# Sample-token depthwise convolution in the head loop as one windowed product and one reduction per channel tile

A Trainium2 kernel in raw Bass, reviewed for correctness before it was run.

## The reference

~~~python
import jax, jax.numpy as jnp
from jax import lax
import numpy as np
D_MODEL = 1024
BATCH = 1
SEQ = 512
DEPTH = 1
DEC_BATCH = 8
DEC_SEQ = 4
PAST_LEN = 4096
PAGE_SIZE = 128
D_CONV = D_MODEL
CONV_WIDTH = 31
CONV_BUF = CONV_WIDTH - 1
M_HEADS = 4
D_M = 2 * D_MODEL
DV = D_M // M_HEADS
DK = DV // 2
D_QK = M_HEADS * DK
D_FF = 4 * D_MODEL
CHUNK = 128
EPS = 1e-6
FGATE_BIAS_INIT = 3.0
IN_SIZES = (D_CONV, D_CONV, D_QK, D_QK, D_M, D_M, M_HEADS, M_HEADS, D_MODEL, D_MODEL)
D_IN = sum(IN_SIZES)
kernel_name = "conformer_mlstm_gated_hybrid_step"
def rmsnorm(x, g):
    xf = x.astype(jnp.float32)
    y = xf * lax.rsqrt(jnp.mean(xf * xf, axis=-1, keepdims=True) + EPS)
    return (y * g.astype(jnp.float32)).astype(x.dtype)
def layernorm(x, g, b):
    xf = x.astype(jnp.float32)
    mu = jnp.mean(xf, axis=-1, keepdims=True)
    xc = xf - mu
    y = xc * lax.rsqrt(jnp.mean(xc * xc, axis=-1, keepdims=True) + EPS)
    return (y * g.astype(jnp.float32) + b.astype(jnp.float32)).astype(x.dtype)
def split_in(proj):
    idx = []
    acc = 0
    for s in IN_SIZES[:-1]:
        acc += s
        idx.append(acc)
    return jnp.split(proj, idx, axis=-1)
def mlstm_scan(q, k, v, ig, lf, C0, n0, m0):
    B, T = q.shape[0], q.shape[1]
    L = min(CHUNK, T)
    NC = T // L
    mask = jnp.tril(jnp.ones((L, L), dtype=bool))
    def chunks(a):
        return jnp.moveaxis(a.reshape((B, NC, L) + a.shape[2:]), 1, 0)
    def step(carry, xs):
        C, n, m = carry
        qc, kc, vc, ic, fc = xs
        b = jnp.cumsum(fc, axis=1)
        D = b[:, :, None, :] - b[:, None, :, :] + ic[:, None, :, :]
        D = jnp.where(mask[None, :, :, None], D, -jnp.inf)
        inter = b + m[:, None, :]
        m_t = jnp.maximum(inter, jnp.max(D, axis=2))
        w_intra = jnp.exp(D - m_t[:, :, None, :])
        w_inter = jnp.exp(inter - m_t)
        s = jnp.einsum('bthk,bshk->btsh', qc, kc) * w_intra
        num = jnp.einsum('btsh,bshv->bthv', s, vc) + w_inter[..., None] * jnp.einsum('bhvk,bthk->bthv', C, qc)
        den = jnp.sum(s, axis=2) + w_inter * jnp.einsum('bhk,bthk->bth', n, qc)
        h = num / jnp.maximum(jnp.abs(den), jnp.exp(-m_t))[..., None]
        bL = b[:, -1]
        dL = bL[:, None, :] - b + ic
        m_new = jnp.maximum(bL + m, jnp.max(dL, axis=1))
        wk = jnp.exp(dL - m_new[:, None, :])
        dec = jnp.exp(bL + m - m_new)
        C_new = dec[..., None, None] * C + jnp.einsum('bsh,bshv,bshk->bhvk', wk, vc, kc)
        n_new = dec[..., None] * n + jnp.einsum('bsh,bshk->bhk', wk, kc)
        return (C_new, n_new, m_new), h
    (C, n, m), h = lax.scan(step, (C0, n0, m0),
                            (chunks(q), chunks(k), chunks(v), chunks(ig), chunks(lf)))
    h = jnp.moveaxis(h, 0, 1).reshape(B, T, M_HEADS, DV)
    return h, C, n, m
def trunk_layer(x, conv_buf, C0, n0, m0, g_pre_mix, w_in, b_in, w_dw, b_dw, g_cln, b_cln,
                w_conv_out, g_mh, w_m_out, w_o, g_post_mix, g_pre_ff, w_ff1, b_ff1, w_ff2, b_ff2,
                g_post_ff):
    B, T, _ = x.shape
    f32 = jnp.float32
    h = rmsnorm(x, g_pre_mix)
    proj = jnp.einsum('btd,de->bte', h, w_in) + b_in
    u_a, u_g, q, k, v, o, ig, fg, gate_conv, gate_m = split_in(proj)
    u = u_a * jax.nn.sigmoid(u_g)
    full = jnp.concatenate([conv_buf.astype(u.dtype), u], axis=1)
    c = lax.conv_general_dilated(full, w_dw[:, None, :], window_strides=(1,), padding='VALID',
                                 dimension_numbers=('NWC', 'WIO', 'NWC'),
                                 feature_group_count=D_CONV) + b_dw
    c = jax.nn.silu(layernorm(c, g_cln, b_cln))
    y_conv = jnp.einsum('btc,cd->btd', c, w_conv_out)
    new_buf = full[:, -CONV_BUF:]
    qh = q.reshape(B, T, M_HEADS, DK).astype(f32) * (DK ** -0.5)
    kh = k.reshape(B, T, M_HEADS, DK).astype(f32)
    vh = v.reshape(B, T, M_HEADS, DV).astype(f32)
    hm, C, n, m = mlstm_scan(qh, kh, vh, ig.astype(f32), jax.nn.log_sigmoid(fg.astype(f32)),
                             C0.astype(f32), n0.astype(f32), m0.astype(f32))
    hm = hm * lax.rsqrt(jnp.mean(hm * hm, axis=-1, keepdims=True) + EPS) \
        * g_mh.reshape(M_HEADS, DV).astype(f32)
    hm = hm.reshape(B, T, D_M).astype(x.dtype) * jax.nn.sigmoid(o)
    y_m = jnp.einsum('btm,md->btd', hm, w_m_out)
    mix = jax.nn.sigmoid(gate_conv) * y_conv + jax.nn.sigmoid(gate_m) * y_m
    x = x + rmsnorm(jnp.einsum('btd,de->bte', mix, w_o), g_post_mix)
    hf = rmsnorm(x, g_pre_ff)
    ff = jnp.einsum('btf,fd->btd', jnp.square(jax.nn.relu(jnp.einsum('btd,df->btf', hf, w_ff1) + b_ff1)), w_ff2) + b_ff2
    x = x + rmsnorm(ff, g_post_ff)
    return x, new_buf, C, n, m
def setup_inputs(seed: int = 0) -> dict:
    key = jax.random.key(seed)
    ks = jax.random.split(key, 32)
    nrm = jax.random.normal
    f32 = jnp.float32
    x_prompt = nrm(ks[0], (BATCH, SEQ, D_MODEL), f32)
    x_sample = nrm(ks[1], (DEC_BATCH, DEC_SEQ, D_MODEL), f32)
    state_conv = nrm(ks[2], (DEPTH, DEC_BATCH, CONV_BUF, D_CONV), f32)
    state_C = 0.1 * nrm(ks[3], (DEPTH, DEC_BATCH, M_HEADS, DV, DK), f32)
    state_n = 0.5 * nrm(ks[4], (DEPTH, DEC_BATCH, M_HEADS, DK), f32)
    state_m = nrm(ks[5], (DEPTH, DEC_BATCH, M_HEADS), f32)
    def gain(k, n):
        return 1.0 + 0.05 * nrm(k, (DEPTH, n), f32)
    f_start = sum(IN_SIZES[:7])
    b_in = 0.02 * nrm(ks[8], (DEPTH, D_IN), f32)
    b_in = b_in.at[:, f_start:f_start + M_HEADS].add(FGATE_BIAS_INIT)
    return {
        "x_prompt": x_prompt,
        "x_sample": x_sample,
        "state_conv": state_conv,
        "state_C": state_C,
        "state_n": state_n,
        "state_m": state_m,
        "g_pre_mix": gain(ks[6], D_MODEL),
        "w_in": nrm(ks[7], (DEPTH, D_MODEL, D_IN), f32) * D_MODEL ** -0.5,
        "b_in": b_in,
        "w_dw": nrm(ks[9], (DEPTH, CONV_WIDTH, D_CONV), f32) * CONV_WIDTH ** -0.5,
        "b_dw": 0.02 * nrm(ks[10], (DEPTH, D_CONV), f32),
        "g_cln": gain(ks[11], D_CONV),
        "b_cln": 0.02 * nrm(ks[12], (DEPTH, D_CONV), f32),
        "w_conv_out": nrm(ks[13], (DEPTH, D_CONV, D_MODEL), f32) * D_CONV ** -0.5,
        "g_mh": gain(ks[14], D_M),
        "w_m_out": nrm(ks[15], (DEPTH, D_M, D_MODEL), f32) * D_M ** -0.5,
        "w_o": nrm(ks[16], (DEPTH, D_MODEL, D_MODEL), f32) * D_MODEL ** -0.5,
        "g_post_mix": gain(ks[17], D_MODEL),
        "g_pre_ff": gain(ks[18], D_MODEL),
        "w_ff1": nrm(ks[19], (DEPTH, D_MODEL, D_FF), f32) * D_MODEL ** -0.5,
        "b_ff1": 0.02 * nrm(ks[20], (DEPTH, D_FF), f32),
        "w_ff2": nrm(ks[21], (DEPTH, D_FF, D_MODEL), f32) * D_FF ** -0.5,
        "b_ff2": 0.02 * nrm(ks[22], (DEPTH, D_MODEL), f32),
        "g_post_ff": gain(ks[23], D_MODEL),
    }
def reference(x_prompt, x_sample, state_conv, state_C, state_n, state_m,
              g_pre_mix, w_in, b_in, w_dw, b_dw, g_cln, b_cln, w_conv_out, g_mh, w_m_out,
              w_o, g_post_mix, g_pre_ff, w_ff1, b_ff1, w_ff2, b_ff2, g_post_ff):
    f32 = jnp.float32
    Bp = x_prompt.shape[0]
    yp, ys = x_prompt, x_sample
    cp_l, Cp_l, np_l, mp_l = [], [], [], []
    cs_l, Cs_l, ns_l, ms_l = [], [], [], []
    for d in range(DEPTH):
        prm = (g_pre_mix[d], w_in[d], b_in[d], w_dw[d], b_dw[d], g_cln[d], b_cln[d],
               w_conv_out[d], g_mh[d], w_m_out[d], w_o[d], g_post_mix[d], g_pre_ff[d],
               w_ff1[d], b_ff1[d], w_ff2[d], b_ff2[d], g_post_ff[d])
        buf0 = jnp.zeros((Bp, CONV_BUF, D_CONV), x_prompt.dtype)
        C0 = jnp.zeros((Bp, M_HEADS, DV, DK), f32)
        n0 = jnp.zeros((Bp, M_HEADS, DK), f32)
        m0 = jnp.zeros((Bp, M_HEADS), f32)
        yp, bp, Cp, npn, mp = trunk_layer(yp, buf0, C0, n0, m0, *prm)
        cp_l.append(bp); Cp_l.append(Cp); np_l.append(npn); mp_l.append(mp)
        ys, bs, Cs, nsn, ms = trunk_layer(ys, state_conv[d], state_C[d], state_n[d], state_m[d], *prm)
        cs_l.append(bs.astype(state_conv.dtype)); Cs_l.append(Cs.astype(state_C.dtype))
        ns_l.append(nsn.astype(state_n.dtype)); ms_l.append(ms.astype(state_m.dtype))
    return (yp, ys,
            jnp.stack(cp_l), jnp.stack(Cp_l), jnp.stack(np_l), jnp.stack(mp_l),
            jnp.stack(cs_l), jnp.stack(Cs_l), jnp.stack(ns_l), jnp.stack(ms_l))
_drawn_inputs = setup_inputs
def setup_inputs(seed=0):
    import zlib
    import numpy as np
    out = dict(_drawn_inputs(seed))
    spreads = {}
    factors = {'b_cln': 5.042, 'b_ff1': 4.228, 'b_ff2': 6.01}
    for name, (base, spread) in spreads.items():
        noise = np.random.default_rng([zlib.crc32(name.encode()), seed]).standard_normal(out[name].shape)
        drawn = base * np.exp(spread * noise) if base else spread * noise
        out[name] = __import__('jax').numpy.asarray(drawn.astype(out[name].dtype))
    for name, factor in factors.items():
        out[name] = (out[name] * factor).astype(out[name].dtype)
    return out
~~~

## The kernel before

This version passed the check below.

Parts that the change does not touch are left out, as marked.

~~~python
import concourse.bass as bass
from concourse import mybir
from contextlib import ExitStack
P = 128
D_MODEL = 1024
KT = D_MODEL // P
SEQ = 512
DEC_B, DEC_T = 8, 4
NS = DEC_B * DEC_T
TT = SEQ + NS
HALF = TT // 2
WIDTH = 31
HIST = WIDTH - 1
SROW = HIST + DEC_T
UCOLS = HIST + SEQ + DEC_B * SROW
HEADS = 4
DV, DK = 512, 256
VT, QT = DV // P, DK // P
ST = SEQ // P
EPS = 1e-6
RING = 4
C_RING = 4
HID = 16
PERHEAD = 2 * QT + 2 * VT
C_GLU = 0
C_HEAD = C_GLU + 2 * KT
C_GATE = C_HEAD + HEADS * PERHEAD
C_CONV = C_GATE + 2 * KT
C_MEM = C_CONV + KT
C_OUT = C_MEM + 2 * KT
C_FF = C_OUT + KT
PERHALF = HID + 2 * KT
N_CHUNKS = C_FF + 2 * PERHALF
USES = ["q0", "q1", "k0", "k1", "v0", "kts", "v1", "v2", "v3", "v4",
        "o0", "cu0", "cu1", "o1", "cu2", "cu3", "o2", "cu4", "cu5", "o3", "cu6", "cu7",
        "pv0", "pv1", "pv2", "pv3", "cc01", "cc23"]
USES_HEAD = len(USES) // 2
BY_CHUNK = {"q0": 0, "q1": 1, "k0": 2, "k1": 3, "v4": 7, "o0": 8, "o1": 9, "o2": 10, "o3": 11}
BY_SLOT = [[n for n in USES[s::2] if n not in BY_CHUNK] for s in range(2)]
S_HEAD = KT
S_GATE = S_HEAD + HEADS * USES_HEAD
S_CONV = S_GATE + KT
S_MEM = S_CONV + KT // 2
S_OUT = S_MEM + KT // 2
S_FF = S_OUT + KT // 2
S_HALF = HID // 2 + KT // 2
COLS = {}
_at = 0
for _name, _n in (("b_ug", 8), ("b_ua", 8), ("b_q", 8), ("b_k", 8), ("b_o", 16), ("b_gc", 8), ("b_gm", 8),
                  ("b_dw", 8), ("g_cln", 8), ("b_cln", 8), ("g_pre_mix", 8), ("g_mh", 16), ("g_post_mix", 8),
                  ("g_pre_ff", 8), ("b_ff1", 32), ("b_ff2", 8), ("g_post_ff", 8)):
    COLS[_name] = _at
    _at += _n
N_COLS = _at
R_NEGM, R_M, R_WINTER, R_WK, R_DEC = 0, TT, 2 * TT, 2 * TT + NS, 2 * TT + 2 * NS
N_ROW = R_DEC + DEC_B
PT_AT = [0, 512, 896, 1152, 1280]
N_PT = 1280 + NS
ST_AT = [(0, 0), (1, 0), (2, 0), (1, 384), (2, 256)]
V_TAPS = [(5, 8), (8, 11), (11, 13), (13, 15)]
C_TAPS = [(17, 19), (19, 19), (19, 21), (21, 22), (22, 24), (24, 25), (25, 26), (26, 27)]
DVE_PER_HEAD = 146
class Steps:
    def __init__(self):
        self.n, self.off = 0, 0
    def loop(self, i, per):
        self.start, self.per, self.off = self.n, per, i * per
    def leave(self, turns):
        assert self.n - self.start == self.per, (self.n - self.start, self.per)
        self.n, self.off = self.start + self.per * turns, 0
    def add(self):
        self.n += 1
        return self.off + self.n
def hybrid_layer(nc, xT, wstream, w_gates, cols, b_gates, b_v, w_dw, hist, c_in, n_in, m_in,
                 yT, conv_p, conv_s, c_p, n_p, m_p, c_s, n_s, m_s):
    f32, f32r = mybir.dt.float32, mybir.dt.float32r
    ALU = mybir.AluOpType
    ACT = mybir.ActivationFunctionType
    X = mybir.AxisListType.X
    rows_dram = nc.dram_tensor("head_rows", (HEADS, N_ROW), f32, kind="Internal").ap()
    ctx = ExitStack()
    with ctx:
        cursor = [4224]
        def at(name, shape, dt, where=None):
            size = 4
            for n in shape[1:]:
                size *= n
            size = (size + 31) // 32 * 32
            where_ = cursor[0] if where is None else where
            t = nc.alloc_sbuf_tensor_at(name, shape, dt, offset=where_)
            if where is None:
                cursor[0] += size
            assert max(cursor[0], where_ + size) <= 229344, (name, cursor[0])
            return t
        wraw = at("wraw", [P, 2, KT, P], f32)
        whi = at("whi", [P, RING, KT, P], f32r)
        wlo = at("wlo", [P, RING, KT, P], f32r)
        col = at("col", [P, N_COLS], f32)
        wdw = at("wdw", [P, KT, WIDTH], f32)
        ones = at("ones", [P, P], f32)
        ident = at("ident", [P, P], f32)
        causal = at("causal", [P, P], f32)
        causal_s = at("causal_s", [NS, DEC_B, DEC_T], f32)
        own = at("own", [NS, DEC_B], f32)
        nold = at("nold", [P, HEADS, QT, DEC_B], f32)
# ... lines 106 to 111 left out
        mcol = at("mcol", [NS, HEADS], f32)
        asmp = at("asmp", [P, KT, 2, NS], f32r, cursor[0])
        rst = at("rst", [P, TT], f32)
        xa0 = cursor[0]
        ahi = at("ahi", [P, KT, TT], f32r)
        alo = at("alo", [P, KT, TT], f32r)
        mhi = at("mhi", [P, 2 * KT, TT], f32r, xa0)
        hm0 = cursor[0]
        hm = at("hm", [P, 2 * KT, TT], f32)
        mlo = at("mlo", [P, 2 * KT, TT], f32r, hm0)
        x0 = at("x0", [P, KT, TT], f32, hm0)
        g0 = hm0 + KT * TT * 4
        wg = at("wg", [P, KT, 36], f32, g0)
        wghi = at("wghi", [P, KT, 36], f32r, g0 + KT * 36 * 4)
        wglo = at("wglo", [P, KT, 36], f32r, g0 + 2 * KT * 36 * 4)
        hidhi = at("hidhi", [P, HID, TT], f32r, hm0)
        u0 = cursor[0]
        u = at("u", [P, KT, UCOLS], f32)
        y = at("y", [P, KT, TT], f32, u0)
        tmp0 = cursor[0]
        vtok = at("vtok", [P, ST + 1, DV], f32)
        pt = at("pt", [P, N_PT], f32)
        kw = at("kw", [P, ST, DK], f32)
        hs0 = cursor[0]
        hs = at("hs", [NS, DV], f32)
        kwh = at("kwh", [NS, DK], f32r, hs0)
        kwl = at("kwl", [NS, DK], f32, hs0 + DK * 4)
        qT = at("qT", [P, QT, TT], f32)
        kT = at("kT", [P, QT, TT], f32)
        hb = at("hb", [P, N_ROW], f32)
        wkp = at("wkp", [P, ST], f32)
        bv = at("bv", [P, DV], f32, cursor[0])
        hr = at("hr", [P, 2, SEQ], f32)
        sg = at("sg", [P, TT], f32, cursor[0])
        sqh = at("sqh", [P, 2, SEQ], f32)
        sqacc = at("sqacc", [P, SEQ], f32)
        rden = at("rden", [P, SEQ], f32)
        qm = at("qm", [P, QT, DEC_B * 36], f32)
        qn = at("qn", [P, QT, NS], f32)
        kn = at("kn", [P, QT, NS], f32)
        nd = at("nd", [P, QT, DEC_B], f32)
        kr = at("kr", [P, QT, DEC_B], f32)
        kws = at("kws", [NS, DK], f32, cursor[0])
        hsq = at("hsq", [NS, DV], f32, cursor[0])
        cst = at("cst", [P, VT, DK], f32, cursor[0])
        kst = at("kst", [96, DEC_B, DK], f32r)
        vst = at("vst", [96, DV], f32r)
        sst = at("sst", [NS, 8], f32)
        accp = at("accp", [P, 2, SEQ], f32)
        accs = at("accs", [P, 2, NS], f32)
        crg = at("crg", [P, C_RING, QT, DV], f32)
        rw = tmp0
        row = {}
        for name in ("ig", "fg", "ex", "B", "a", "M", "one"):
            row[name] = at("row_" + name, [HEADS, TT], f32, rw)
            rw += TT * 4
        rout = at("rout", [HEADS, N_ROW], f32, rw)
        rw += N_ROW * 4
        m0 = at("m0", [HEADS, DEC_B], f32, rw)
        bg = at("bg", [36, 1], f32, rw + 32)
        assert rw + 64 <= hs0 + DV * 4
        late = tmp0
        bhi = at("bhi", [P, KT, TT], f32r, late)
# ... lines 175 to 185 left out
        psum = [ctx.enter_context(nc.psum_tensor(f"product{s}", [P, 2, 512], f32)) for s in range(2)]
        side = ctx.enter_context(nc.psum_tensor("side", [P, 4, 512], f32))
        def tok(ap):
            return ap.rearrange("p (a n) -> p a n", a=2)
        def sem(name):
            return ctx.enter_context(nc.semaphore(name))
# ... lines 192 to 201 left out
        drained = [sem(f"drained{s}") for s in range(2)]
        pool_step, dve_step, ex_ready = sem("pool_step"), sem("dve_step"), sem("ex_ready")
        sq_ready, sq_added, stat_ready = sem("sq_ready"), sem("sq_added"), sem("stat_ready")
        ms_ready, root_ready, table_in = sem("ms_ready"), sem("root_ready"), sem("table_in")
# ... lines 206 to 243 left out
        def apart(eng):
            eng.nop(nofuse=True)
        def halves(ap):
            return ap.rearrange("p a (s n) -> p (a s) n", s=2)
        def slot(s):
            return psum[s][:, :, 0:HALF]
        @block.sync
        def _(sp):
# ... lines 252 to 258 left out
            for s in range(2):
                sp.dma_start(wraw[:, s, :, :], wstream[s, :, :, :]).then_inc(raw_in[s], 16)
            sp.dma_start(wdw[:, :, :], w_dw).then_inc(const_in, 16)
            sp.dma_start(nold[:, :, :, :], n_in).then_inc(const_in, 16)
            def load(first, last):
                with sp.Fori(first, last) as i:
                    for s in range(2):
                        sp.wait_ge(lo_done, 2 * i + (s - 1))
                        sp.dma_start(wraw[:, s, :, :],
                                     stream[bass.ds(i, 1), s, :, :, :].rearrange("a p k m -> p (a k) m")).then_inc(raw_in[s], 16)
            load(1, (C_OUT + 4) // 2)
            sp.wait_ge(mixed, KT)
# ... lines 271 to 282 left out
        def _(pool):
# ... lines 284 to 288 left out
            pool.memset(own[:, :], 1.0).then_inc(pool_step, 1)
            pool.memset(u[:, :, 0:HIST], 0.0).then_inc(pool_step, 1)
            pool.memset(qm[:, :, :], 0.0).then_inc(pool_step, 1)
            pool.memset(row["one"][:, :], 1.0).then_inc(pool_step, 1)
# ... lines 293 to 297 left out
            pool.affine_select(out=causal_s[:, :, :], in_=causal_s[:, :, :], compare_op=ALU.is_ge, fill=-1e30, base=0,
                               pattern=[[DEC_T, DEC_B], [1, DEC_T]], channel_multiplier=-1).then_inc(pool_step, 1)
            pool.wait_ge(pool_step, 12)
            pool.affine_select(out=causal_s[:, :, :], in_=causal_s[:, :, :], compare_op=ALU.is_ge, fill=-1e30, base=0,
                               pattern=[[-DEC_T, DEC_B], [0, DEC_T]], channel_multiplier=1).then_inc(pool_step, 1)
            pool.affine_select(out=own[:, :], in_=own[:, :], compare_op=ALU.is_ge, fill=0.0, base=0,
                               pattern=[[-DEC_T, DEC_B]], channel_multiplier=1).then_inc(pool_step, 1)
            pool.wait_ge(pool_step, 14)
            pool.affine_select(out=own[:, :], in_=own[:, :], compare_op=ALU.is_ge, fill=0.0, base=DEC_T - 1,
                               pattern=[[DEC_T, DEC_B]], channel_multiplier=-1).then_inc(pool_step, 1)
            for ct in range(KT):
                dst = u[:, ct, HIST + SEQ:].rearrange("p (b r) -> p b r", r=SROW)[:, :, 0:HIST]
# ... lines 310 to 317 left out
            def rows_load(h):
                pool.dma_start(hb[:, :], rows_dram[bass.ds(h, 1), :].broadcast_to([P, N_ROW])).then_inc(hb_in, 16)
            def bias_load(h):
                pool.dma_start(bv[:, :], b_v[bass.ds(h, 1), :].broadcast_to([P, DV])).then_inc(bv_in, 16)
            def state_load(h, b):
                s = b % C_RING
                pool.dma_start(crg[:, s, :, :], c_in5[bass.ds(h, 1), b, :, :, :].rearrange("a p k v -> p (a k) v")).then_inc(c_loaded[s], 16)
            def state_saved(h, b):
                pool.wait_ge(c_saved[b % C_RING], 16 * (DEC_B // C_RING) * h + 16 * (b // C_RING + 1))
            def states(h):
                for b in range(DEC_B):
                    wait_drained(pool, h, f"cu{b}")
                    apart(pool)
                    s = b % C_RING
                    pool.dma_start(c_s5[bass.ds(h, 1), b, :, :, :].rearrange("a p k v -> p (a k) v"), crg[:, s, :, :]).then_inc(c_saved[s], 16)
                    if 1 <= b and b - 1 + C_RING < DEC_B:
                        state_saved(h, b - 1)
                        state_load(h, b - 1 + C_RING)
            def prompt_state(h):
                for name in ("cc01", "cc23"):
                    wait_drained(pool, h, name)
                apart(pool)
                pool.dma_start(c_p[bass.ds(h, 1), :, :, :].rearrange("a v p k -> p (a v) k"), cst[:, :, :]).then_inc(cst_saved, 16)
            rows_load(0)
            bias_load(0)
# ... lines 343 to 347 left out
            for ct in range(KT):
                pool.dma_start(conv_p[:, ct, :], u[:, ct, SEQ:SEQ + HIST]).then_inc(conv_saved, 16)
                src = u[:, ct, HIST + SEQ:].rearrange("p (b r) -> p b r", r=SROW)[:, :, DEC_T:SROW]
                pool.dma_start(conv_s[:, ct, :, :], src).then_inc(conv_saved, 16)
            with pool.Fori(0, HEADS - 1) as h:
                states(h)
# ... lines 354 to 376 left out
        def _(act):
            def hi(i, per, k):
# ... lines 379 to 381 left out
                act.activation(whi[:, k % RING, :, :], wraw[:, k % 2, :, :], ACT.Copy).then_inc(hi_done, 1)
            def squares(n, src, k, depth=2):
                if not isinstance(n, int) or n >= depth:
                    act.wait_ge(sq_added, n - (depth - 1))
                if not isinstance(n, int):
                    apart(act)
                act.activation(fr[:, k:k + 1, :], src, ACT.Square).then_inc(sq_ready, 1)
            def root(n, sums, count):
                if n > 1:
# ... lines 391 to 443 left out
            with act.Fori(0, HEADS) as h:
                def use(name):
                    return wait_filled(act, h, name)
                def was_drained(name):
                    wait_drained(act, h, name)
# ... lines 449 to 457 left out
                for s in range(ST - 1):
                    act.activation(pt[:, PT_AT[s] + P:PT_AT[s] + SEQ - P * s], hb[:, R_NEGM + P * (s + 1):R_NEGM + SEQ],
                                   ACT.Exp, bias=acol[:, s, bass.ds(h, 1)]).then_inc(w_ready, 1)
                split(5)
                s = use("k0")
# ... lines 463 to 469 left out
                for s in range(ST):
                    d = pt[:, PT_AT[s]:PT_AT[s] + P]
                    act.activation(d, d, ACT.Exp, bias=acol[:, s, bass.ds(h, 1)]).then_inc(w_ready, 1)
                d = pt[0:NS, PT_AT[ST]:N_PT]
                act.activation(d, d, ACT.Exp, bias=acol[0:NS, ST, bass.ds(h, 1)]).then_inc(w_ready, 1)
                was_drained("kts")
                act.activation(kwh[:, :], kws[:, :], ACT.Copy).then_inc(kh_ready, 1)
# ... lines 477 to 516 left out
                act.wait_ge(np_ready, h + 1)
                act.activation(npn[:, bass.ds(h, 1), :], side[:, 2:3, P:P + QT], ACT.Copy).then_inc(np_used, 1)
                for half in range(2):
                    s = use(("cc01", "cc23")[half])
# ... lines 521 to 612 left out
        def _(dve):
            V = nc.vector
            st = Steps()
            def mark(ins):
                ins.then_inc(dve_step, 1)
                return st.add()
            def lo(i, per, k):
                dve.wait_ge(hi_done, per * i + (k + 1))
                V.tensor_tensor(wlo[:, k % RING, :, :], wraw[:, k % 2, :, :], whi[:, k % RING, :, :].bitcast(f32),
                                ALU.subtract).then_inc(lo_done, 1)
            def add_square(n, k, base=None):
                dve.wait_ge(sq_ready, n + 1)
                if base is None:
                    dve.wait_ge(sq_added, n)
                V.tensor_tensor(sqs[:, :], sqs[:, :], fr[:, k, :], ALU.add).then_inc(sq_added, 1)
            rst3 = rst[:, :].rearrange("p (a t) -> p a t", a=1)
            def operands(m, src, gain, dst_hi, dst_lo, between=()):
                def make(j):
                    if j >= 2:
# ... lines 632 to 650 left out
            def glu(i):
                for k in range(4):
                    lo(i, 4, k + 3)
                    if k % 2 == 1:
# ... lines 655 to 659 left out
                        V.scalar_tensor_tensor(tile(u, j, HIST + HALF, SEQ - HALF), psum[1][:, 1:2, 0:SEQ - HALF], c("b_ua", j),
                                               sg[:, HALF:SEQ].rearrange("p (a t) -> p a t", a=1), ALU.add, ALU.mult).then_inc(u_done, 1)
                        new = tile(u, j, HIST + SEQ, DEC_B * SROW).rearrange("p a (b r) -> p (a b) r", r=SROW)[:, :, HIST:SROW]
                        V.scalar_tensor_tensor(new, psum[1][:, 1, SEQ - HALF:HALF].rearrange("p (b t) -> p b t", t=DEC_T),
                                               c("b_ua", j), sg[:, SEQ:TT].rearrange("p (b t) -> p b t", t=DEC_T),
                                               ALU.add, ALU.mult).then_inc(drained[1], 1)
            glu(0)
# ... lines 667 to 669 left out
            r2 = lambda name: row[name][:, :].rearrange("p (a n) -> p a n", a=2)
            n = mark(V.tensor_scalar(r2("fg"), side[32:36, 0:2, 0:HALF], bg[32:36, :], None, ALU.add))
            dve.wait_ge(dve_step, n)
            V.scalar_tensor_tensor(row["ex"][:, :], row["fg"][:, :], -1.0, row["fg"][:, :], ALU.mult, ALU.min).then_inc(fx_ready, 1)
            ig = mark(V.tensor_scalar(r2("ig"), side[0:4, 0:2, 0:HALF], bg[0:4, :], None, ALU.add))
            dve.wait_ge(ln_ready, 1)
            lf = mark(V.scalar_tensor_tensor(row["fg"][:, :], row["fg"][:, :], 0.0, row["ex"][:, :], ALU.min, ALU.subtract))
            dve.wait_ge(dve_step, lf)
            mark(V.tensor_tensor_scan(row["B"][:, 0:SEQ], row["one"][:, 0:SEQ], row["fg"][:, 0:SEQ], 0.0, ALU.mult, ALU.add))
            seq = lambda name: row[name][:, SEQ:TT].rearrange("h (b t) -> h b t", t=DEC_T)
            n = mark(V.tensor_copy(seq("B")[:, :, 0], seq("fg")[:, :, 0]))
            for t in range(1, DEC_T):
                dve.wait_ge(dve_step, n)
                n = mark(V.tensor_tensor(seq("B")[:, :, t], seq("B")[:, :, t - 1], seq("fg")[:, :, t], ALU.add))
            dve.wait_ge(dve_step, n)
            n = mark(V.tensor_tensor(row["a"][:, :], row["ig"][:, :], row["B"][:, :], ALU.subtract))
            dve.wait_ge(dve_step, n)
            mark(V.tensor_tensor_scan(row["M"][:, 0:SEQ], row["a"][:, 0:SEQ], row["a"][:, 0:SEQ], 0.0, ALU.max, ALU.max))
            n = mark(V.tensor_tensor(seq("M")[:, :, 0], seq("a")[:, :, 0], m0[:, :], ALU.max))
            for t in range(1, DEC_T):
                dve.wait_ge(dve_step, n)
                n = mark(V.tensor_tensor(seq("M")[:, :, t], seq("M")[:, :, t - 1], seq("a")[:, :, t], ALU.max))
            dve.wait_ge(dve_step, n)
            mark(V.tensor_tensor(rout[:, R_M:R_M + TT], row["B"][:, :], row["M"][:, :], ALU.add))
            mark(V.tensor_scalar(rout[:, R_NEGM:R_NEGM + TT], row["M"][:, :], -1.0, None, ALU.mult))
            last = seq("M")[:, :, DEC_T - 1]
            V.tensor_tensor(rout[:, R_WINTER:R_WK].rearrange("h (b t) -> h b t", t=DEC_T),
                            m0[:, :].rearrange("h (b a) -> h b a", a=1).broadcast_to([HEADS, DEC_B, DEC_T]), seq("M"),
                            ALU.subtract).then_inc(rex_ready, 1)
            V.tensor_tensor(rout[:, R_WK:R_DEC].rearrange("h (b t) -> h b t", t=DEC_T), seq("a"),
                            seq("M")[:, :, DEC_T - 1:DEC_T].broadcast_to([HEADS, DEC_B, DEC_T]), ALU.subtract).then_inc(rex_ready, 1)
            V.tensor_tensor(rout[:, R_DEC:N_ROW], m0[:, :], last, ALU.subtract).then_inc(rex_ready, 1)
            dve.wait_ge(rex_done, 1)
            dve.wait_ge(dve_step, st.n)
            V.tensor_copy(row["one"][:, 0:4], row["one"][:, 4:8]).then_inc(rows_ready, 1)
            with dve.Fori(1, KT // 2) as i:
                glu(i)
            dve.wait_ge(hist_in, 16 * KT)
            dve.wait_ge(rowT_used, ST + 3)
            dve.wait_ge(rows_out, 16)
            dve.wait_ge(small_saved, 32)
            dve.wait_ge(u_done, 2 * KT)
            dve.wait_ge(drained[1], KT)
            with dve.Fori(0, HEADS) as h:
                st.loop(h, DVE_PER_HEAD)
                hh = bass.ds(h, 1)
                def use(name):
                    return wait_filled(dve, h, name)
                def was_drained(name):
                    wait_drained(dve, h, name)
                def split(k):
                    lo(h, PERHEAD, C_HEAD + k)
                def taps(first, last):
                    for tap in range(first, last):
                        for q in range(2):
                            w = wdw[:, bass.ds(2 * h + q, 1), tap].rearrange("p a -> p (a)")
                            src = tile(u, 2 * h + q, tap, SEQ)
                            ssrc = tile(u, 2 * h + q, HIST + SEQ, DEC_B * SROW).rearrange("p a (b r) -> p (a b) r", r=SROW)[:, :, tap:tap + DEC_T]
                            ap, sp_ = accp[:, q:q + 1, :], accs[:, q, :].rearrange("p (b t) -> p b t", t=DEC_T)
                            for kind, (sum_, rows) in enumerate(((ap, src), (sp_, ssrc))):
                                if tap == 0:
                                    ins = V.tensor_scalar(sum_, rows, w, c("b_dw", 2 * h + q), ALU.mult, ALU.add)
                                else:
                                    dve.wait_ge(dve_step, conv_at[2 * q + kind])
                                    ins = V.scalar_tensor_tensor(sum_, rows, w, sum_, ALU.mult, ALU.add)
                                conv_at[2 * q + kind] = mark(ins)
                conv_at = [0] * 4
                split(3)
                s = use("q0")
                V.tensor_scalar(halves(qT[:, 0:1, :]), slot(s), c("b_q", 2 * h), DK ** -0.5, ALU.add, ALU.mult).then_inc(drained[s], 1)
                taps(0, 2)
                split(4)
                s = use("q1")
                V.tensor_scalar(halves(qT[:, 1:2, :]), slot(s), c("b_q", 2 * h + 1), DK ** -0.5, ALU.add, ALU.mult).then_inc(drained[s], 1)
                dve.wait_ge(hb_in, 16 * h + 16)
                for s in range(ST):
                    V.tensor_tensor(pt[:, PT_AT[s]:PT_AT[s] + P], hb[:, R_NEGM + P * s:R_NEGM + P * (s + 1)], causal[:, :],
                                    ALU.add).then_inc(w_diag, 1)
                V.tensor_tensor(pt[0:NS, PT_AT[ST]:N_PT], hb[0:NS, R_NEGM + SEQ:R_NEGM + TT],
                                causal_s[:, :, :].rearrange("s b t -> s (b t)"), ALU.add).then_inc(w_diag, 1)
                was_drained("q0")
                was_drained("q1")
                qd = [qm[:, kk, :].rearrange("p (b c) -> p b c", c=36)[:, :, 0:DEC_T] for kk in range(QT)]
                for kk in range(QT):
                    V.tensor_tensor(qd[kk], qT[:, kk, SEQ:TT].rearrange("p (b t) -> p b t", t=DEC_T),
                                    hb[:, R_WINTER:R_WK].rearrange("p (b t) -> p b t", t=DEC_T), ALU.mult).then_inc(ops_ready, 1)
                split(5)
                dve.wait_ge(ops_ready, 5 * h + 2)
                for kk in range(QT):
                    V.tensor_tensor(qn[:, kk, :].rearrange("p (b t) -> p b t", t=DEC_T), qd[kk],
                                    nold[:, hh, kk, :].rearrange("p a (b c) -> p (a b) c", c=1).broadcast_to([P, DEC_B, DEC_T]),
                                    ALU.mult).then_inc(ops_ready, 1)
                split(6)
                taps(2, 4)
                split(7)
                was_drained("k1")
                n = 0
                for kk in range(QT):
                    n = mark(V.tensor_tensor(kn[:, kk, :], kT[:, kk, SEQ:TT], hb[:, R_WK:R_DEC], ALU.mult))
                for kk in range(QT):
                    n = mark(V.tensor_tensor(nd[:, kk, :], nold[:, hh, kk, :].rearrange("p a b -> p (a b)"), hb[:, R_DEC:N_ROW], ALU.mult))
                dve.wait_ge(dve_step, n)
                for kk in range(QT):
                    n = mark(V.tensor_reduce(kr[:, kk, :], kn[:, kk, :].rearrange("p (b t) -> p b t", t=DEC_T), X, ALU.add))
                dve.wait_ge(dve_step, n)
                for kk in range(QT):
                    V.tensor_tensor(nnew[:, hh, kk, :].rearrange("p a b -> p (a b)"), nd[:, kk, :], kr[:, kk, :], ALU.add).then_inc(nn_ready, 1)
                taps(4, 5)
                dve.wait_ge(bv_in, 16 * h + 16)
                for s_ in range(ST + 1):
                    s = use(f"v{s_}")
                    if s_ < ST:
                        V.tensor_tensor(vtok[:, s_, :], psum[s][:, 0, :], bv[:, :], ALU.add).then_inc(drained[s], 1)
                    else:
                        n = mark(V.tensor_tensor(vtok[0:NS, ST, :], psum[s][0:NS, 0, :], bv[0:NS, :], ALU.add))
                        dve.wait_ge(dve_step, n)
                        V.tensor_tensor(vtok[0:NS, ST, :], psum[s][NS:2 * NS, 0, :], vtok[0:NS, ST, :], ALU.add).then_inc(drained[s], 1)
                    if s_ == 0:
                        s = use("kts")
                        V.tensor_scalar(kws[:, :], psum[s][0:NS, 0, 0:DK], wkcol[:, hh], None, ALU.mult).then_inc(drained[s], 1)
                        dve.wait_ge(kh_ready, h + 1)
                        V.tensor_tensor(kwl[:, :], kws[:, :], kwh[:, :].bitcast(f32), ALU.subtract).then_inc(kl_ready, 1)
                    if s_ < ST:
                        taps(*V_TAPS[s_])
                split(8)
                dve.wait_ge(vs_hi, h + 1)
                V.tensor_tensor(vst[NS:2 * NS, :], vtok[0:NS, ST, :], vst[0:NS, :].bitcast(f32), ALU.subtract).then_inc(ops_ready, 1)
                taps(15, 17)
                dve.wait_ge(st_ready, 5 * h + 5)
                for s in range(ST + 1):
                    dve.wait_ge(w_ready, 8 * h + ST + s)
                    bank, at_ = ST_AT[s]
                    n_, w_ = (P, SEQ - P * s) if s < ST else (NS, NS)
                    d = pt[0:n_, PT_AT[s]:PT_AT[s] + w_]
                    V.tensor_tensor(d, d, side[0:n_, bank, at_:at_ + w_], ALU.mult).then_inc(pt_ready, 1)
                split(9)
                split(10)
                for k in range(VT):
                    split(11 + k)
                    if k == 0:
                        dve.wait_ge(den_abs, h + 1)
                        dve.wait_ge(expm_ready, h + 1)
                        n = mark(V.tensor_tensor(rden[:, :], rden[:, :], hb[:, R_M:R_M + SEQ], ALU.max))
                        dve.wait_ge(sden_abs, h + 1)
                        n2 = mark(V.tensor_tensor(sst[:, 0:1], sst[:, 0:1], mcol[:, hh], ALU.max))
                    for b in (2 * k, 2 * k + 1):
                        s = use(f"cu{b}")
                        V.scalar_tensor_tensor(crg[:, b % C_RING, :, :], crg[:, b % C_RING, :, :], hb[:, R_DEC + b:R_DEC + b + 1],
                                               psum[s][:, :, :], ALU.mult, ALU.add).then_inc(drained[s], 1)
                        if b == 1:
                            dve.wait_ge(dve_step, n2)
                            n = mark(V.reciprocal(rden[:, :], rden[:, :]))
                            n2 = mark(V.reciprocal(sst[:, 1:2], sst[:, 0:1]))
                        else:
                            taps(*C_TAPS[b])
                dve.wait_ge(snum_ready, h + 1)
                dve.wait_ge(dve_step, n2)
                V.tensor_scalar(hs[:, :], side[0:NS, 3, :], sst[:, 1:2], None, ALU.mult).then_inc(hs_ready, 1)
                dve.wait_ge(dve_step, n)
                for k in range(VT):
                    s = use(f"pv{k}")
                    if k >= 2:
                        dve.wait_ge(hsq_ready, VT * h + (k - 1))
                    V.tensor_tensor(hr[:, k % 2, :], psum[s][:, 0, :], rden[:, :], ALU.mult).then_inc(drained[s], 1)
                    was_drained(f"pv{k}")
                    d = tile(hm, 4 * h + k, 0, SEQ)
                    n = mark(V.tensor_tensor(d, d, hr[:, k % 2:k % 2 + 1, :], ALU.mult))
                    if k >= 1:
                        dve.wait_ge(hsq_ready, VT * h + (k + 1))
                        if k >= 2:
                            dve.wait_ge(hsum_ready, 3 * h + (k - 1))
                        V.tensor_tensor(sqacc[:, :], sqacc[:, :], sqh[:, k % 2, :], ALU.add).then_inc(hsum_ready, 1)
                taps(27, 29)
                dve.wait_ge(hs_std, h + 1)
                V.tensor_scalar(hs[:, :], hs[:, :], sst[:, 4:5], None, ALU.mult).then_inc(hs_norm, 1)
                taps(29, WIDTH)
                dve.wait_ge(conv_saved, 16 * 2 * KT)
                dve.wait_ge(dve_step, conv_at[3])
                apart(dve)
                for q in range(2):
                    mark(V.tensor_copy(tile(u, 2 * h + q, 0, SEQ), accp[:, q:q + 1, :]))
                    m = mark(V.tensor_copy(tile(u, 2 * h + q, SEQ, NS), accs[:, q:q + 1, :]))
                dve.wait_ge(hst_ready, h + 1)
                for k in range(VT):
                    d = tile(hm, 4 * h + k, SEQ, NS)
                    V.scalar_tensor_tensor(d, side[:, 3:4, NS * k:NS * (k + 1)], c("g_mh", 4 * h + k), d, ALU.mult,
                                           ALU.mult).then_inc(hst_used, 1)
                dve.wait_ge(std_ready, h + 1)
                dve.wait_ge(dve_step, m)
                apart(dve)
                for k in range(VT):
                    d = tile(hm, 4 * h + k, 0, SEQ)
                    ins = V.scalar_tensor_tensor(d, d, c("g_mh", 4 * h + k), sqacc[:, :].rearrange("p (a t) -> p a t", a=1), ALU.mult, ALU.mult)
                    if k < VT - 1:
                        mark(ins)
                    else:
                        ins.then_inc(head_done, 1)
            st.leave(HEADS)
            dve.wait_ge(head_done, HEADS)
            dve.wait_ge(cst_saved, 16 * HEADS)
            for s in range(C_RING):
                dve.wait_ge(c_saved[s], 16 * (DEC_B // C_RING) * HEADS)
            dve.wait_ge(dve_step, st.n)
            V.memset(sqs[:, :], 0.0).then_inc(conv_ready, 1)
            dve.wait_ge(mean_ready, 1)
            n = mark(V.tensor_scalar(mu[:, :].rearrange("p (a n) -> p a n", a=2), side[:, 2:4, 0:HALF], 1.0 / D_MODEL, None, ALU.mult))
            dve.wait_ge(dve_step, n)
            dve.wait_ge(conv_ready, 1)
            with dve.Fori(0, KT // 4) as i:
# ... lines 879 to 915 left out
            dve.wait_ge(sq_added, 2 * KT)
            n = mark(V.memset(sqs[:, :], 0.0))
            dve.wait_ge(dve_step, n)
            with dve.Fori(0, KT // 4) as i:
                for k in range(4):
# ... lines 921 to 937 left out
            n = mark(V.memset(sqs[:, :], 0.0))
            dve.wait_ge(dve_step, n)
            for f in range(2):
                cf = C_FF + PERHALF * f
# ... lines 942 to 975 left out
        def _(pe):
            def mm(out, lhsT, rhs, start, stop, check=False):
                return pe.matmul(out, lhsT, rhs, start=start, stop=stop, skip_group_check=check)
            def part(s, w, xhi, xlo, kt, first=True, last=True, x_at=0):
# ... lines 980 to 983 left out
                return ins
            def product(s, w, xhi, xlo, first=True, last=True, x_at=0, arrive=None):
                for kt in range(KT):
                    if arrive is not None:
# ... lines 988 to 1006 left out
            def free(s, n):
                pe.wait_ge(drained[s], n)
            def column_sums(src, banks):
                for g in range(2):
                    ins = mm(side[:, banks + g, 0:HALF], ones[:, :], src[:, HALF * g:HALF * (g + 1)], True, True)
# ... lines 1012 to 1042 left out
            with pe.Fori(0, HEADS) as h:
# ... lines 1044 to 1153 left out
                ins.then_inc(hst_ready, 1)
            def alternate(i, k, c0, s0, xhi, xlo, arrive=None):
                w = ring(i, 4, c0 + k)
                free(k % 2, 2 * i + (s0 + k // 2))
# ... lines 1158 to 1212 left out
def kernel(x_prompt, x_sample, state_conv, state_C, state_n, state_m, g_pre_mix, w_in, b_in, w_dw, b_dw, g_cln, b_cln,
# ... lines 1214 to 1220 left out
    o_o, o_ig, o_fg, o_gc, o_gm = 6144, 8192, 8196, 8200, 9224
    def chunks(m, rows=0):
        m = m[rows:rows + D_MODEL]
        return m.reshape(KT, P, m.shape[1] // P, P).transpose(2, 1, 0, 3)
# ... lines 1225 to 1260 left out
    for name, a in ins.items():
        arrays["in_" + name] = np.ascontiguousarray(a)
        aps[name] = nc.dram_tensor("in_" + name, a.shape, mybir.dt.float32, kind="ExternalInput").ap()
    for name, shape in outs.items():
        aps[name] = nc.dram_tensor("out_" + name, shape, mybir.dt.float32, kind="ExternalOutput").ap()
# ... lines 1266 to 1277 left out
~~~

## The change

The depthwise convolution of the 32 sample tokens took 31 small multiply-add instructions per channel tile on the Vector engine, each waiting on the one before. The change replaces them with one multiply over an overlapping window view of `u` (8 sequences, 4 steps, 31 taps) against the broadcast tap weights, followed by one reduction over the taps. The products go into `swin`, which borrows the space of `sqh`. The bias `b_dw` is now added when the sums are copied back into `u`, and prompt taps run between product and sum to cover the wait.

~~~diff
--- before.py
+++ after.py
@@ -58,9 +58,9 @@
 N_PT = 1280 + NS
 ST_AT = [(0, 0), (1, 0), (2, 0), (1, 384), (2, 256)]
 V_TAPS = [(5, 8), (8, 11), (11, 13), (13, 15)]
 C_TAPS = [(17, 19), (19, 19), (19, 21), (21, 22), (22, 24), (24, 25), (25, 26), (26, 27)]
-DVE_PER_HEAD = 146
+DVE_PER_HEAD = 88
 class Steps:
     def __init__(self):
         self.n, self.off = 0, 0
     def loop(self, i, per):
@@ -143,8 +143,9 @@
         bv = at("bv", [P, DV], f32, cursor[0])
         hr = at("hr", [P, 2, SEQ], f32)
         sg = at("sg", [P, TT], f32, cursor[0])
         sqh = at("sqh", [P, 2, SEQ], f32)
+        swin = at("swin", [P, DEC_B, DEC_T, WIDTH], f32, cursor[0] - 2 * SEQ * 4)
         sqacc = at("sqacc", [P, SEQ], f32)
         rden = at("rden", [P, SEQ], f32)
         qm = at("qm", [P, QT, DEC_B * 36], f32)
         qn = at("qn", [P, QT, NS], f32)
@@ -723,18 +724,24 @@
                     for tap in range(first, last):
                         for q in range(2):
                             w = wdw[:, bass.ds(2 * h + q, 1), tap].rearrange("p a -> p (a)")
                             src = tile(u, 2 * h + q, tap, SEQ)
-                            ssrc = tile(u, 2 * h + q, HIST + SEQ, DEC_B * SROW).rearrange("p a (b r) -> p (a b) r", r=SROW)[:, :, tap:tap + DEC_T]
-                            ap, sp_ = accp[:, q:q + 1, :], accs[:, q, :].rearrange("p (b t) -> p b t", t=DEC_T)
-                            for kind, (sum_, rows) in enumerate(((ap, src), (sp_, ssrc))):
-                                if tap == 0:
-                                    ins = V.tensor_scalar(sum_, rows, w, c("b_dw", 2 * h + q), ALU.mult, ALU.add)
-                                else:
-                                    dve.wait_ge(dve_step, conv_at[2 * q + kind])
-                                    ins = V.scalar_tensor_tensor(sum_, rows, w, sum_, ALU.mult, ALU.add)
-                                conv_at[2 * q + kind] = mark(ins)
-                conv_at = [0] * 4
+                            sum_ = accp[:, q:q + 1, :]
+                            if tap == 0:
+                                ins = V.tensor_scalar(sum_, src, w, c("b_dw", 2 * h + q), ALU.mult, ALU.add)
+                            else:
+                                dve.wait_ge(dve_step, conv_at[q])
+                                ins = V.scalar_tensor_tensor(sum_, src, w, sum_, ALU.mult, ALU.add)
+                            conv_at[q] = mark(ins)
+                def sample_products(q):
+                    rows = tile(u, 2 * h + q, HIST + SEQ, DEC_B * SROW)
+                    windows = bass.AP(rows.tensor, rows.offset, [rows.ap[0], [SROW, DEC_B], [1, DEC_T], [1, WIDTH]])
+                    w = wdw[:, bass.ds(2 * h + q, 1), :].rearrange("p (a b) w -> p a b w", a=1)
+                    return mark(V.tensor_tensor(swin[:, :, :, :], windows, w.broadcast_to([P, DEC_B, DEC_T, WIDTH]), ALU.mult))
+                def sample_sum(q, n):
+                    dve.wait_ge(dve_step, n)
+                    return mark(V.tensor_reduce(accs[:, q, :].rearrange("p (b t) -> p b t", t=DEC_T), swin[:, :, :, :], X, ALU.add))
+                conv_at = [0] * 2
                 split(3)
                 s = use("q0")
                 V.tensor_scalar(halves(qT[:, 0:1, :]), slot(s), c("b_q", 2 * h), DK ** -0.5, ALU.add, ALU.mult).then_inc(drained[s], 1)
                 taps(0, 2)
@@ -788,10 +795,14 @@
                         s = use("kts")
                         V.tensor_scalar(kws[:, :], psum[s][0:NS, 0, 0:DK], wkcol[:, hh], None, ALU.mult).then_inc(drained[s], 1)
                         dve.wait_ge(kh_ready, h + 1)
                         V.tensor_tensor(kwl[:, :], kws[:, :], kwh[:, :].bitcast(f32), ALU.subtract).then_inc(kl_ready, 1)
-                    if s_ < ST:
+                    if s_ < 2:
                         taps(*V_TAPS[s_])
+                    elif s_ < ST:
+                        n = sample_products(s_ - 2)
+                        taps(*V_TAPS[s_])
+                        sums_at = sample_sum(s_ - 2, n)
                 split(8)
                 dve.wait_ge(vs_hi, h + 1)
                 V.tensor_tensor(vst[NS:2 * NS, :], vtok[0:NS, ST, :], vst[0:NS, :].bitcast(f32), ALU.subtract).then_inc(ops_ready, 1)
                 taps(15, 17)
@@ -843,13 +854,13 @@
                 dve.wait_ge(hs_std, h + 1)
                 V.tensor_scalar(hs[:, :], hs[:, :], sst[:, 4:5], None, ALU.mult).then_inc(hs_norm, 1)
                 taps(29, WIDTH)
                 dve.wait_ge(conv_saved, 16 * 2 * KT)
-                dve.wait_ge(dve_step, conv_at[3])
+                dve.wait_ge(dve_step, conv_at[1])
                 apart(dve)
                 for q in range(2):
                     mark(V.tensor_copy(tile(u, 2 * h + q, 0, SEQ), accp[:, q:q + 1, :]))
-                    m = mark(V.tensor_copy(tile(u, 2 * h + q, SEQ, NS), accs[:, q:q + 1, :]))
+                    m = mark(V.tensor_scalar(tile(u, 2 * h + q, SEQ, NS), accs[:, q:q + 1, :], c("b_dw", 2 * h + q), None, ALU.add))
                 dve.wait_ge(hst_ready, h + 1)
                 for k in range(VT):
                     d = tile(hm, 4 * h + k, SEQ, NS)
                     V.scalar_tensor_tensor(d, side[:, 3:4, NS * k:NS * (k + 1)], c("g_mh", 4 * h + k), d, ALU.mult,
~~~

## The check

The check is the build for the chip, then a run in the instruction-level simulator with its race detector on. The run must end, and the outputs must be finite and agree with the reference within bounds. The ways it can end:

A. it passes
B. a data race: two accesses to the same memory (SBUF, PSUM or DRAM) that nothing orders, a PSUM bank conflict among them
C. a semaphore race: a wait that different increments can meet, or an increment or clear that is not ordered with a wait and can change what the wait sees
D. deadlock or hang: instructions wait on each other for ever, whether the build finds the cycle, the simulator stops, or the run times out
E. NaN or inf turns up in an output or on the way
F. wrong values: finite, but they differ from the reference by more than the check allows
G. a read of memory that was never written or still holds another tile's data, or an access out of bounds
H. the build refuses the kernel: no space, an operand or instruction that the hardware rules do not allow, or a check of the builder such as low-precision accumulation
I. the chip stops the program with an error

## The review, before the run

**Space.** `swin` is 8·4·31·4 = 3968 bytes. It starts at `cursor[0] - 2 * SEQ * 4`, exactly the start of `sqh` (4096 bytes), so it ends inside `sqh`. `sg` shares that start, but in the visible code the Vector engine uses it only in `glu`, before the head loop.

**`swin` against `sqh`.**
- From the visible waits, ACT squares `hr` into `sqh` only after the `pv` drains.
- The Vector engine issues those drains well after both sums. It has also waited on `dve_step` beyond the second sum by then: tap 16 waits on tap 15, which is marked after it.
- In the next head, the products come after `dve.wait_ge(hsq_ready, VT * h + (k + 1))` for every k up to 3. They also follow the `sqacc` additions, whose result returns through `std_ready`.
- Both directions are closed, provided the omitted ACT lines use `sqh` only for those squares.

**`swin` between q = 0 and q = 1.** This is the place that deserves the least trust.
- `sample_sum(0)` reads `swin` at the end of `s_ == 2`. One `vtok` addition follows, then `sample_products(1)` overwrites `swin`.
- `sums_at` is never waited on, and `use("v3")` waits on the PE, whose slot was freed by v1. Only Vector program order separates the read from the write.
- This is write-after-read on one in-order engine. The hazard the Trainium skill's VectorE page measures is the opposite one, a read of a value just written, and that one is guarded by `dve.wait_ge(dve_step, n)`.
- The passing version has a similar case. `hr[:, 0, :]` is rewritten at k = 2 after the k = 0 multiply read it, with no wait on that multiply's own mark. There, however, `was_drained("pv1")` waits on a later Vector instruction, so the precedent is not exact. Some race risk stays.

**Step count.**
- Prompt taps give 31·2 = 62 marks, products 2 and sums 2.
- The rest are kn/nd/kr 6, v4 1, the two maxima 2, reciprocals 2, `hm` products 4, copies 4 and final scalings 3, which is 22.
- The total is 88 = `DVE_PER_HEAD`. The old count checks too: 124 + 22 = 146.
- The tap ranges still cover 0 to 30 once, because `C_TAPS[1]` is empty.

**Result ordering.** `conv_at[1]` after tap 30 is later than both sums, so the copy reads finished `accp` and `accs`. The next head writes `accs` after `dve.wait_ge(dve_step, m)`. No new cross-engine wait appears and every self-wait targets an earlier mark, so there is no deadlock and no second source of increments.

**Window indices.** The offset is 34b + t + tap, at most 7·34 + 3 + 30 = 271, inside the 272 columns of `rows`. That matches the old slice `tap:tap + DEC_T`. History and new rows are covered by `hist_in`, `u_done` and `drained[1]` before the loop. `u` columns 512 to 543 overlap sample columns 542 and 543, but they are overwritten only after the products have read them.

**Access patterns.**
- Each tensor operand has a partition dim plus at most three free dims, within the three-dimensional patterns the skill's DVE operand page gives for tensor_tensor.
- Both SBUF inputs start at partition 0.
- `w` goes [P,1,31] to [P,1,1,31] and broadcasts to [P,8,4,31]. The reduction over X leaves [P,8,4], the shape of the rearranged `accs`.
- `windows` is hand-built from `rows.offset`, which depends on the loop register. If the constructor did not keep that register part, heads 1 to 3 would read the wrong channels or the build would refuse. Passing the offset expression through is the natural use, but no other line shown confirms it.

**Numerics.** Everything is fp32, 31 terms, with the bias added once at the end. The prompt path keeps its bias in tap 0. The rounding difference is negligible.

Chances: A 70%, B 14%, C 1%, D 2%, E 1%, F 4%, G 2%, H 5%, I 1%.

Forecast: A.

## The result

The version failed with a data race.

~~~text
RaceCondition: Single-core race (core 0)
WRITE(swin_95) without proper synchronization with prior op READ(swin_95) which is DVE instruction #138, but this WRITE is only synchronized with DVE instructions through #135.
Prior Instruction I-2760 : DVE TensorReduce wait:S[dve_step]>=R[DVE_tmp_2757] out=[dt.float32@accs_110_set:[[64, 128], [1, 32]]] in=[dt.float32@swin_95_set:[[992, 128], [31, 32], [1, 31]]] op=AluOpType.add axis=AxisListType.X  update:S[dve_step]++1
Current Instruction I-2765 : DVE TensorTensor out=[dt.float32@swin_95_set:[[992, 128], [1, 992]]] in=[dt.float32@u_79_set:R[DVE_tmp_2770][[6512, 128], [34, 8], [1, 4], [1, 31]], dt.float32@wdw_53_set:R[DVE_tmp_2245][[248, 128], [0, 8], [0, 4], [1, 31]]] op=AluOpType.mult  update:S[dve_step]++1
~~~

## The repair

A later version passed the same check. Against the failing version:

~~~diff
--- before.py
+++ after.py
@@ -793,18 +793,20 @@
                         V.tensor_tensor(vtok[0:NS, ST, :], psum[s][NS:2 * NS, 0, :], vtok[0:NS, ST, :], ALU.add).then_inc(drained[s], 1)
                     if s_ == 0:
                         s = use("kts")
                         V.tensor_scalar(kws[:, :], psum[s][0:NS, 0, 0:DK], wkcol[:, hh], None, ALU.mult).then_inc(drained[s], 1)
                         dve.wait_ge(kh_ready, h + 1)
                         V.tensor_tensor(kwl[:, :], kws[:, :], kwh[:, :].bitcast(f32), ALU.subtract).then_inc(kl_ready, 1)
                     if s_ < 2:
                         taps(*V_TAPS[s_])
                     elif s_ < ST:
+                        if s_ == 3:
+                            dve.wait_ge(dve_step, sums_at)
                         n = sample_products(s_ - 2)
                         taps(*V_TAPS[s_])
                         sums_at = sample_sum(s_ - 2, n)
                 split(8)
                 dve.wait_ge(vs_hi, h + 1)
                 V.tensor_tensor(vst[NS:2 * NS, :], vtok[0:NS, ST, :], vst[0:NS, :].bitcast(f32), ALU.subtract).then_inc(ops_ready, 1)
                 taps(15, 17)
                 dve.wait_ge(st_ready, 5 * h + 5)
                 for s in range(ST + 1):
~~~

## Why

The fault is one buffer, `swin`, used twice per head with no wait before the second writer that covers the first reader. The lines are `n = sample_products(s_ - 2)` and `sums_at = sample_sum(s_ - 2, n)`, in the loop `for s_ in range(ST + 1)`. `sums_at` is assigned and never waited on.

Vector order, from the first product at `s_ == 2` on, is:

1. `sample_products(0)` writes `swin`.
2. `taps(11, 13)` issues four instructions: tap 11 for q = 0 and 1, then tap 12 for q = 0 and 1.
3. `sample_sum(0)` waits for step 1 and reduces `swin` into `accs`.
4. At `s_ == 3`, `use("v3")` is followed by one addition into `vtok`.
5. `sample_products(1)` writes all 992 elements of `swin` again.

The message can be counted out from this list. If the reduction is #138 and these instructions are numbered consecutively, tap 12 is #136 and #137, tap 11 is #134 and #135, and the first product is #133.

The last tap-12 instruction waits on `conv_at[1]`, which is tap 11 for q = 1: #135. The reduction itself waits only on the product, #133. `use("v3")` adds nothing later: v3 is entry 8 of `USES`, so its slot was last used by v1, entry 6, whose drain precedes the first product.

The strongest wait before step 5 therefore reaches #135, as the tool says: "only synchronized with DVE instructions through #135". The read to be covered is #138. The write itself carries no wait in the message. The checker does not take program order on the Vector engine as ordering for this write after that read.

The repair adds `if s_ == 3:` and `dve.wait_ge(dve_step, sums_at)` before the second product. At that point `sums_at` is the mark of the first sum, including the per-trip offset that `Steps.add` puts in. The wait is met only once the reduction has completed, so the second product cannot overwrite products still being read.

That is a real ordering and not a way round the check. No other line changed. The wait adds no marked instruction, so `DVE_PER_HEAD = 88` still holds.

The opposite pair needed nothing new. The second sum is covered before the next head's first product, because tap 16 waits on tap 15, marked after that sum. The repaired version passed with only the one added wait, which agrees with this.

The message also closes the doubt over the hand-built window. Its input is `u_79_set:R[DVE_tmp_2770]` with `[34, 8], [1, 4], [1, 31]`, so the register part of the offset was kept. That the failing version's values were right is not shown by its own run, but the repaired version computes the same expressions and passed.

The number #138 puts the report in head 0.

## On a chip

Nothing shown settles whether a chip would go wrong here. The Trainium skill's VectorE page measures stale same-engine reads after writes, and says one intervening Vector operation removes them; it does not measure a write after a read. Here the `vtok` addition stands between the reduction and the second product on an in-order queue, so harm looks unlikely, but that is an inference.

## The review in hindsight

The review named the exact place and the missing wait: "`sums_at` is never waited on" and "Only Vector program order separates the read from the write." It then forecast a pass, with 14% on B.

The step that went wrong is "This is write-after-read on one in-order engine. The hazard the Trainium skill's VectorE page measures is the opposite one". It used a statement about measured hardware harm to answer a question about what the race detector accepts. It judged, without evidence, that program order would probably be enough for the detector.

The supporting precedent did not carry the point. Before `hr[:, 0, :]` is rewritten at k = 2, `was_drained("pv1")` has waited on an instruction issued after the k = 0 multiply. That read was therefore covered by a completed wait. The review saw this and wrote "the precedent is not exact", which left no precedent for an uncovered overwrite.

The check it ran for the second sum, "tap 16 waits on tap 15, which is marked after it", gives the opposite answer for the first sum. Of the waits before the second product, the one that reaches furthest along the Vector order is tap 12's on tap 11, and both were issued before the reduction.

## What to carry to other kernels

When a scratch buffer is reused on one engine without Tile, find for each overwrite how far the waits that engine has passed reach, and check that they cover every read of the old contents, not only the write that made them. The race detector here demanded this even though both instructions were on the Vector engine. A step value that is stored and never waited on, as `sums_at` was, marks a place to count. A precedent for leaving a wait out counts only if it too lacks a covering wait, so work out what its waits reach before leaning on it.
